# Transformer block: forgetting and stick-breaking attention, then top-four expert feed-forward

A Trainium2 kernel in raw Bass, and a series of changes to it. Each change is traced through the code, then its result is given.

The kernel normalises 512 tokens, runs eight forgetting-attention and eight stick-breaking heads, projects and adds the residual, then routes each token to four of 32 experts and sums and normalises the results. SP streams weights through a ring of 12 slots in SBUF; ScalarE and VectorE split each weight piece into a high and a low part, and TensorE accumulates three products into eight PSUM banks. The expert phase works through 32 items of up to 128 rows and up to 15 overflow items; for each, GPSIMD copies one column of `gtab` or `stab` and issues an indirect DMA that gathers token rows or scatters result rows. Each engine runs its own program, and semaphores, most of whose counts grow through the loops, order the hand-overs of slots, banks and tables.

## The inputs

The reference program's inputs, by name, type and shape:

~~~text
x: float32 [1, 512, 1024]
norm1_g: float32 [1, 1024]
w_in: float32 [1, 1024, 3080]
b_f: float32 [1, 8]
g_fox: float32 [1, 512]
g_sb: float32 [1, 512]
w_out: float32 [1, 1024, 1024]
norm2_g: float32 [1, 1024]
w_router: float32 [1, 1024, 32]
b_router: float32 [1, 32]
w1: float32 [1, 32, 1024, 2048]
b1: float32 [1, 32, 2048]
w2: float32 [1, 32, 1024, 1024]
b2: float32 [1, 32, 1024]
norm_f_g: float32 [1024]
~~~

## The kernel

This version passes the check below. Parts that the changes do not touch are left out, as marked.

~~~python
import concourse.bass as bass
from concourse import mybir
from contextlib import ExitStack
F32 = mybir.dt.float32
F32R = mybir.dt.float32r
BF16 = mybir.dt.bfloat16
I32 = mybir.dt.int32
U32 = mybir.dt.uint32
ACT = mybir.ActivationFunctionType
ALU = mybir.AluOpType
AX = mybir.AxisListType
P = 128
D = 1024
KT = D // P
S = 512
TT = S // P
NH = 8
HD = 64
HW = NH * HD
E = 32
TOPK = 4
FF = D
EPS = 1e-5
LIMIT = 7.0
ALPHA = 1.702
MASKED = -1e30
BANK = 512
SLOT = 2048
SLOTS = 12
PIECE = 1024
STAGES = 4
UNITS = NH * TT
OVER = S * TOPK // P - 1
ITEMS = E + OVER
W_IN_PIECES = 2 * SLOTS
W_OUT_PIECES = KT
MOE0 = W_IN_PIECES + W_OUT_PIECES
OPROJ_PIECES = W_OUT_PIECES
W1P, W2P = 2 * KT, KT
EMPTY = 8192.0
def build(nc, x, norm1_g, w_in, b_f, g_fox, g_sb, w_out, norm2_g, w_router, b_router, w1, b1, w2, b2,
# ... lines 42 to 46 left out
    with ExitStack() as ctx:
        def sb(name, shape, dt=F32):
            return ctx.enter_context(nc.sbuf_tensor(name, shape, dt))
        def sem(name):
            return ctx.enter_context(nc.semaphore(name))
        tn_d = nc.dram_tensor("tn_scratch", (S, D), F32, kind="Internal").ap()
        x2_d = nc.dram_tensor("x2_scratch", (S, D), F32, kind="Internal").ap()
        y_d = nc.dram_tensor("y_scratch", (S * TOPK, D), F32, kind="Internal").ap()
# ... lines 55 to 90 left out
        def slot(z):
            return ring[:, z * SLOT:(z + 1) * SLOT]
# ... lines 93 to 118 left out
        bank = [ctx.enter_context(nc.psum_tensor(f"bank{i}", [P, BANK], F32)) for i in range(8)]
# ... lines 120 to 147 left out
        loga_ready, a_ready, pvs_done = sem("loga_ready"), sem("a_ready"), sem("pvs_done")
        mix_hi, mix_sq, mix_lo = sem("mix_hi"), sem("mix_sq"), sem("mix_lo")
        ssm_done, rm_ready, oproj, x2_add = sem("ssm_done"), sem("rm_ready"), sem("oproj"), sem("x2_add")
        rsm_ready = sem("rsm_ready")
        x2_in, x2_sq, x2_rs, tn_ready = sem("x2_in"), sem("x2_sq"), sem("x2_rs"), sem("tn_ready")
        x2_out, tn_out = sem("x2_out"), sem("tn_out")
        tn_turned, tT_copied, logits_done, lg_copied = (sem(n) for n in ("tn_turned", "tT_copied", "logits_done", "lg_copied"))
        exp4, onehots, counted, slots_ready, tab_mm, tables = (sem(n) for n in ("exp4", "onehots", "counted", "slots_ready", "tab_mm", "tables"))
        bias_hi, bias_lo = sem("bias_hi"), sem("bias_lo")
        gath_zero = sem("gath_zero")
        idx_copied, gathered, x_turned, xT_hi_r, xT_lo_r = (sem(n) for n in ("idx_copied", "gathered", "x_turned", "xT_hi_ready", "xT_lo_ready"))
        sel1_r, sel2_r, sel1_used, clipped, sig_done, act_made = (sem(n) for n in ("sel1_ready", "sel2_ready", "bias1_added", "clipped", "sig_done", "act_made"))
        gs_made, weight_ready = sem("gs_made"), sem("weight_ready")
        a_turned, aT_hi_r, aT_lo_r, y_ready = (sem(n) for n in ("a_turned", "aT_hi_ready", "aT_lo_ready", "y_ready"))
        sidx_copied, scattered, all_scattered = sem("sidx_copied"), sem("scattered"), sem("all_scattered")
        fin_in, fin_sum, fin_sq, fin_rs, fin_ready, out_done = (sem(n) for n in ("fin_in", "fin_sum", "fin_sq", "fin_rs", "fin_ready", "out_done"))
        steps = {n: sem(n + "_steps") for n in ("pool", "act", "dve")}
        count = {n: 0 for n in steps}
        def link(eng, name, ins):
            count[name] += 1
            ins.then_inc(steps[name], 1)
            eng.wait_ge(steps[name], count[name])
        def piece_ap(g):
            if g < W_IN_PIECES:
                return ring[:, g * PIECE:(g + 1) * PIECE]
            h = g - W_IN_PIECES
            return ring[:, 5 * SLOT + h * PIECE:5 * SLOT + (h + 1) * PIECE]
        def moe_slot(c):
            return (c + 9) % SLOTS
        def loads_before(z):
            return 2 if 5 <= z < 9 else 1
        class Run:
            def __init__(self, first, n, base):
                self.first, self.n, self.base = first, n, base
                self.turn0 = (base - MOE0) // (2 * SLOTS)
        MAIN = Run(0, E, MOE0)
        REST = Run(E, OVER, MOE0 + E * (W1P + W2P))
        block = ctx.enter_context(nc.Block())
        @block.sync
        def _(sp):
            for t in range(TT):
                sp.dma_start(xs[t], x_d[t * P:(t + 1) * P, :]).then_inc(x_in, 16)
                if t == 0:
                    sp.dma_start(g1b, norm1_g[0:1, :].partition_broadcast(P)).then_inc(x_in, 16)
            for z in range(SLOTS):
                group, half = z // 2, z % 2
                c0 = group * HW + (NH if group >= 3 else 0)
                sp.dma_start(slot(z).rearrange("p (k n) -> p k n", k=4),
                             w_in_d.rearrange("(k p) n -> p k n", p=P)[:, 4 * half:4 * half + 4, c0:c0 + HW]
                             ).then_inc(full[z], 16)
            for z in range(5, 9):
                sp.wait_ge(split_lo, 2 * z + 2)
                sp.dma_start(slot(z).rearrange("p (k n) -> p k n", k=2),
                             w_out_d.rearrange("(k p) n -> p k n", p=P)[:, 2 * (z - 5):2 * (z - 5) + 2, :]
                             ).then_inc(full[z], 16)
            def load_w1(e, k, z):
                sp.dma_start(slot(z), w1_d[e, k]).then_inc(full[z], 16)
            for c in range(3):
                sp.wait_ge(split_lo, 2 * moe_slot(c) + 2)
                load_w1(0, c, moe_slot(c))
            sp.wait_ge(z_ready, UNITS)
            sp.wait_ge(s_ready, UNITS)
            sp.wait_ge(mix_sq, 2 * NH)
            for t in range(TT):
                sp.dma_start(x2[t], x_d[t * P:(t + 1) * P, :]).then_inc(x2_in, 16)
            sp.dma_start(g2b, norm2_g[0:1, :].partition_broadcast(P)).then_inc(g2_in, 16)
            sp.wait_ge(mix_hi, 2 * NH)
            sp.dma_start(wrt, w_router_d.rearrange("(k p) e -> p k e", p=P)).then_inc(wrt_in, 16)
            sp.dma_start(brt, b_router[0:1, :]).then_inc(wrt_in, 16)
            for c in range(3, 6):
                load_w1(0, c, moe_slot(c))
            for t in range(TT):
                sp.wait_ge(tn_ready, t + 1)
                sp.dma_start(tn_d[t * P:(t + 1) * P, :], tn[t]).then_inc(tn_out, 16)
                sp.dma_start(x2_d[t * P:(t + 1) * P, :], x2[t]).then_inc(x2_out, 16)
            for h in range(2):
                sp.wait_ge(split_lo, MOE0)
                sp.dma_start(slot(7)[32 * h:32 * h + 32, :], b1[0]).then_inc(bias_in, 16)
                sp.dma_start(slot(8)[32 * h:32 * h + 32, 0:D], b2[0]).then_inc(bias_in, 16)
            sp.wait_ge(logits_done, TT)
            load_w1(0, 6, moe_slot(6))
            sp.wait_ge(tables, 1)
            load_w1(0, 7, moe_slot(7))
            def load_body(e_w1, e_w2, c, waits):
                z = (c + 5) % SLOTS
                if waits is not None:
                    sp.wait_ge(split_lo, waits)
                if c < KT:
                    src = w1_d[e_w1, c] if isinstance(e_w1, int) else \
                        w1_d[bass.ds(e_w1, 1), c].rearrange("e p n -> p (e n)")
                    sp.dma_start(slot(z), src).then_inc(full[z], 16)
                else:
                    k = 2 * (c - KT)
                    src = w2_d[e_w2, k:k + 2].rearrange("k p n -> p k n") if isinstance(e_w2, int) else \
                        w2_d[bass.ds(e_w2, 1), k:k + 2].rearrange("e k p n -> p (e k) n")
                    sp.dma_start(slot(z).rearrange("p (k n) -> p k n", k=2), src).then_inc(full[z], 16)
            for c in range(SLOTS):
                if c == 2:
                    sp.wait_ge(bias_lo, 2)
                load_body(1, 0, c, MOE0 if c < 4 else MOE0 + 2 * (c - 4) + 2)
            with sp.Fori(2, E) as t:
                for c in range(SLOTS):
                    load_body(t, t - 1, c, t * 24 + (MOE0 - 30 + 2 * c))
            last = MOE0 + 24 * E - 8
            for c in range(KT, SLOTS):
                sp.wait_ge(split_lo, last + 2 * (c - KT) - 24 + 2)
                z = ((last - MOE0) // 2 + (c - KT) + 9) % SLOTS
                k = 2 * (c - KT)
                sp.dma_start(slot(z).rearrange("p (k n) -> p k n", k=2),
                             w2_d[E - 1, k:k + 2].rearrange("k p n -> p k n")).then_inc(full[z], 16)
            sp.wait_ge(tables, 1)
            n_over = sp.value_load(novi[0:1, 0:1], min_val=0, max_val=OVER)
            with sp.If(n_over > 0):
                def expert(i):
                    return sp.value_load(eidtab[0:1, bass.ds(i, 1)] if not isinstance(i, int) else
                                         eidtab[0:1, i:i + 1], min_val=0, max_val=E - 1)
                e0 = expert(0)
                b = REST.base
                for c in range(KT):
                    z = moe_slot(c)
                    sp.wait_ge(split_lo, b + 2 * c - 24 + 2)
                    sp.dma_start(slot(z), w1_d[bass.ds(e0, 1), c].rearrange("e p n -> p (e n)")).then_inc(full[z], 16)
                with sp.Fori(1, OVER) as t:
# ... lines 271 to 283 left out
            for t in range(TT):
                o = t * 5 * D
                sp.dma_start(ring[:, o:o + D], x2_d[t * P:(t + 1) * P, :]).then_inc(fin_in, 16)
                sp.dma_start(ring[:, o + D:o + 5 * D],
                             y_d.rearrange("(t j) d -> t (j d)", j=TOPK)[t * P:(t + 1) * P, :]).then_inc(fin_in, 16)
            for t in range(TT):
                sp.wait_ge(fin_ready, t + 1)
# ... lines 291 to 293 left out
        @block.gpsimd
        def _(pool):
            pool.dma_start(wfraw[:], w_in_d.rearrange("(k p) n -> p k n", p=P)[:, :, 3 * HW:3 * HW + NH]).then_inc(vec_in, 16)
            pool.dma_start(bfc, b_f.rearrange("a h -> h a"), allow_slow_non_contiguous=True).then_inc(vec_in, 16)
            pool.dma_start(gmix[:, 0:4], g_fox[0].rearrange("(c p) -> p c", p=P), allow_slow_non_contiguous=True).then_inc(vec_in, 16)
            pool.dma_start(gmix[:, 4:8], g_sb[0].rearrange("(c p) -> p c", p=P), allow_slow_non_contiguous=True).then_inc(vec_in, 16)
            def fill(ap, value):
                link(pool, "pool", nc.gpsimd.memset(ap, value))
            def choose(ap, pattern, op, fill_value, base, mult):
                return nc.gpsimd.affine_select(out=ap, in_=ap, pattern=pattern, compare_op=op, fill=fill_value,
                                               base=base, channel_multiplier=mult)
            made = [0]
            def constant(ins):
                made[0] += 1
                ins.then_inc(consts, 1)
                pool.wait_ge(consts, made[0])
            def count_up(ap, pattern, base, mult):
                return nc.gpsimd.iota(ap, pattern, base=base, channel_multiplier=mult,
                                      allow_small_or_imprecise_dtypes=True)
            fill(identF[:], 0.0)
            constant(choose(identF[:], [[-1, P]], ALU.not_equal, 1.0, 0, 1))
            constant(nc.gpsimd.memset(epsc, EPS))
            fill(identB[:], 0.0)
            constant(choose(identB[:], [[-1, P]], ALU.not_equal, 1.0, 0, 1))
            fill(maskF[:], 0.0)
            constant(choose(maskF[:], [[-1, P]], ALU.is_ge, MASKED, 0, 1))
            fill(maskS[:], 0.0)
            constant(choose(maskS[:], [[1, P]], ALU.is_gt, MASKED, 0, -1))
            fill(neg_tri[:], -1.0)
            constant(choose(neg_tri[:], [[-1, P]], ALU.is_ge, 0.0, 0, 1))
            constant(nc.gpsimd.memset(neg_one[:], -1.0))
            fill(before[:], 1.0)
            constant(choose(before[:], [[1, P]], ALU.is_gt, 0.0, 0, -1))
            constant(nc.gpsimd.memset(ones[:], 1.0))
            constant(count_up(iotas[:], [[1, P]], 0, 0))
            constant(count_up(cols[0:32, 62:63], [[0, 1]], 0, 1))
            constant(count_up(cols[32:64, 62:63], [[0, 1]], 0, 1))
            constant(count_up(row1, [[TOPK * P, TT], [1, TOPK]], 1, TOPK))
            pool.wait_ge(split_lo, 10)
            fill(sel8, 0.0)
            constant(choose(sel8, [[-1, NH], [0, P]], ALU.not_equal, 1.0, 0, 1))
            def gather(i):
                if not (isinstance(i, int) and i == 0):
                    pool.wait_ge(x_turned, i)
                nc.gpsimd.tensor_copy(gidx[:], gtab[:, i:i + 1] if isinstance(i, int) else gtab[:, bass.ds(i, 1)]
                                      ).then_inc(idx_copied, 1)
                pool.wait_ge(idx_copied, i + 1)
                nc.gpsimd.indirect_dma_start(out=gath, out_offset=None, in_=tn_d[:, :],
                                             in_offset=bass.IndirectOffsetOnAxis(ap=gidx[:, 0:1], axis=0),
                                             bounds_check=S - 1, oob_is_err=False).then_inc(gathered, 16)
            def scatter(i):
                pool.wait_ge(y_ready, i + 1)
                nc.gpsimd.tensor_copy(sidx[:], stab[:, i:i + 1] if isinstance(i, int) else stab[:, bass.ds(i, 1)]
                                      ).then_inc(sidx_copied, 1)
                pool.wait_ge(sidx_copied, i + 1)
                nc.gpsimd.indirect_dma_start(out=y_d[:, :], out_offset=bass.IndirectOffsetOnAxis(ap=sidx[:, 0:1], axis=0),
                                             in_=yout, in_offset=None,
                                             bounds_check=S * TOPK - 1, oob_is_err=False).then_inc(scattered, 16)
                pool.wait_ge(scattered, i * 16 + 16)
            pool.wait_ge(tn_out, 16 * TT)
            pool.wait_ge(logits_done, TT)
            nc.gpsimd.memset(gath, 0.0).then_inc(gath_zero, 1)
            pool.wait_ge(gath_zero, 1)
            pool.wait_ge(tables, 1)
            for i in range(3):
                gather(i)
            with pool.Fori(2, E - 1) as i:
                scatter(i - 2)
                gather(i + 1)
            for i in range(E - 3, E):
                scatter(i)
            n_over = pool.value_load(novi[0:1, 0:1], min_val=0, max_val=OVER)
            with pool.If(n_over > 0):
                gather(E)
                gather(E + 1)
                with pool.Fori(E + 1, ITEMS - 1) as i:
                    gather(i + 1)
                    scatter(i - 1)
                for i in range(ITEMS - 2, ITEMS):
                    scatter(i)
            nc.gpsimd.memset(gidx[:], 0).then_inc(all_scattered, 1)
        @block.scalar
        def _(act):
            def hi(dst, src, wait_full, wait_used):
                if wait_full is not None:
                    act.wait_ge(*wait_full)
                if wait_used is not None:
                    act.wait_ge(used, wait_used)
                nc.scalar.copy(dst, src).then_inc(split_hi, 1)
            def hi_early(g):
                z = g // 2 if g < W_IN_PIECES else 5 + (g - W_IN_PIECES) // 2
                hi(stage_hi[:, g % STAGES, :], piece_ap(g),
                   (full[z], 16 if g < W_IN_PIECES else 32) if g % 2 == 0 else None,
                   g - STAGES + 1 if STAGES <= g < W_IN_PIECES + STAGES else None)
            for t in range(TT):
                act.wait_ge(x_in, 16 * (TT + 1))
                nc.scalar.activation(sqjunk, xs[t], ACT.Square, accum_out=ss1[:, t:t + 1]).then_inc(h_sq, 1)
                act.wait_ge(h_sq, t + 1)
            act.wait_ge(consts, 2)
# ... lines 393 to 403 left out
            def qk_evac(group):
                tile0 = {0: 0, 1: 4, 3: 8, 4: 12}[group]
                act.wait_ge(used, 4 * group + 4)
                for c in range(4):
                    nc.scalar.activation(qk[:, tile0 + c, :], bank[4 * (group % 2) + c][:], ACT.Copy,
                                         scale=HD ** -0.5 if group in (0, 3) else 1.0).then_inc(qk_copied, 1)
# ... lines 410 to 420 left out
            def sb_exp(u):
                n = (u % TT + 1) * P
                act.wait_ge(loga_ready, u + 1)
                if u >= 2:
                    act.wait_ge(pvs_done, u - 1)
                nc.scalar.activation(abuf[:, u % 2, 0:n], bank[3 + u % 3][:, 0:n], ACT.Exp).then_inc(a_ready, 1)
            def mix_evac(n):
                half = slice(64 * (n % 2), 64 * (n % 2) + 64)
                for kind, b, done in ((0, 6, pvf_done), (1, 7, pvs_done)):
                    act.wait_ge(done, TT * (n + 1))
                    c = 4 * kind + n // 2
                    nc.scalar.activation(hT_hi[half, c, :], bank[b][half, :], ACT.Copy,
                                         scale=gmix[half, c:c + 1]).then_inc(mix_hi, 1)
                    nc.scalar.activation(qk[half, 8 * kind + n // 2, :], bank[b][half, :], ACT.Square).then_inc(mix_sq, 1)
            for u in range(UNITS + 2):
                if u < UNITS:
# ... lines 437 to 480 left out
            def hi_moe(j, z, turns, used_at):
                h = j % 2
                hi(stage_hi[:, j % STAGES, :], slot(z)[:, h * PIECE:(h + 1) * PIECE],
                   (full[z], turns) if h == 0 else None, used_at)
            def x_evac(t):
                act.wait_ge(x_turned, t + 1)
                for h in range(2):
                    nc.scalar.copy(xT_hi[:, 4 * h:4 * h + 4, :], bank[6 + h][:].rearrange("p (k t) -> p k t", k=4)).then_inc(xT_hi_r, 1)
            def a_evac(t):
                act.wait_ge(a_turned, t + 1)
                for h in range(2):
                    nc.scalar.copy(aT_hi[:, 4 * h:4 * h + 4, :], bank[6 + h][:].rearrange("p (k t) -> p k t", k=4)).then_inc(aT_hi_r, 1)
            def sigmoid(t):
                act.wait_ge(clipped, 2 * t + 1)
                act.wait_ge(act_made, t)
                nc.scalar.activation(sig, glu, ACT.Sigmoid, scale=ALPHA).then_inc(sig_done, 1)
            def y_evac(t, used_at):
                act.wait_ge(used, used_at)
                act.wait_ge(scattered, t * 16)
                act.wait_ge(weight_ready, t + 1)
                for h in range(2):
                    ins = nc.scalar.activation(yout[:, h * BANK:(h + 1) * BANK], bank[4 + h][:], ACT.Copy,
                                               scale=wcol[:])
                ins.then_inc(y_ready, 1)
            def run_items(run):
                q0, n, b, T0 = run.first, run.n, run.base, run.turn0
                ub = b - OPROJ_PIECES
                def turns(z, k):
                    return 16 * (loads_before(z) + k)
# ... lines 510 to 517 left out
                x_evac(q0 + 1)
                def body(r, first=False, last=False):
                    t = r + q0
                    for j in range(W1P + W2P):
# ... lines 522 to 544 left out
            run_items(MAIN)
            act.wait_ge(tables, 1)
            n_over = act.value_load(novi[0:1, 0:1], min_val=0, max_val=OVER)
            with act.If(n_over > 0):
# ... lines 549 to 556 left out
        def _(dve):
            def chained(ins):
                link(dve, "dve", ins)
            def lo(dst, src, hi_ap, g1):
                dve.wait_ge(split_hi, g1)
                nc.vector.tensor_tensor(dst, src, hi_ap.bitcast(F32), ALU.subtract).then_inc(split_lo, 1)
            def lo_early(g):
                lo(stage_lo[:, g % STAGES, :], piece_ap(g), stage_hi[:, g % STAGES, :], g + 1)
# ... lines 565 to 568 left out
                                               op0=ALU.mult, op1=ALU.mult).then_inc(h_norm, 1)
            dve.wait_ge(f_split, 1)
            nc.vector.tensor_tensor(wfr[:, 1, :], wfraw[:].rearrange("p k h -> p (k h)"), wfr[:, 0, :].bitcast(F32),
                                    ALU.subtract).then_inc(f_split, 1)
            for j in range(2 * TT):
                t, h = j // 2, j % 2
                dve.wait_ge(h_hi, j + 1)
                a = (slice(None), slice(4 * h, 4 * h + 4), slice(t * P, (t + 1) * P))
                nc.vector.tensor_tensor(hT_lo[a], bank[4 + j % 4][:].rearrange("p (k t) -> p k t", k=4),
                                        hT_hi[a].bitcast(F32), ALU.subtract).then_inc(h_lo, 1)
                if j == 3:
                    for g in range(STAGES):
                        lo_early(g)
            def v_evac(group):
                dve.wait_ge(used, 4 * group + 4)
                for t in range(TT):
                    o = 0 if group == 2 else HW
                    nc.vector.tensor_copy(vbuf[:, t, o:o + HW], bank[4 * (group % 2) + t][:]).then_inc(v_copied, 1)
            for group in range(6):
                for g in range(4 * (group + 1), 4 * (group + 2)):
                    if g < W_IN_PIECES:
                        lo_early(g)
                if group in (2, 5):
                    v_evac(group)
            dve.wait_ge(f_mm, 1)
            dve.wait_ge(consts, 14)
            fu, m = csum, spbuf[0:NH, 0:S]
            nc.vector.tensor_scalar(fu, bank[0][0:NH, :], bfc, None, ALU.add).then_inc(f_steps, 1)
            dve.wait_ge(f_steps, 1)
            nc.vector.scalar_tensor_tensor(out=negc, in0=fu, scalar=-1.0, in1=fu, op0=ALU.mult, op1=ALU.min).then_inc(f_steps, 1)
            chained(nc.vector.tensor_scalar(m, fu, -1.0, 0.0, ALU.mult, ALU.max))
            dve.wait_ge(f_steps, 4)
            nc.vector.tensor_tensor_scan(fu, m, negc, 0.0, ALU.add, ALU.add).then_inc(negc_ready, 1)
            def sp_ap(u):
                i = u % TT
                o = 1280 * (u // TT % 2) + P * i * (i + 1) // 2
                return spbuf[:, o:o + P * (i + 1)]
            def mix_lo_part(n):
                half = slice(64 * (n % 2), 64 * (n % 2) + 64)
                for kind in range(2):
                    c = 4 * kind + n // 2
                    dve.wait_ge(mix_sq, 2 * n + kind + 1)
                    nc.vector.scalar_tensor_tensor(out=hT_lo[half, c, :], in0=bank[6 + kind][half, :],
                                                   scalar=gmix[half, c:c + 1], in1=hT_hi[half, c, :].bitcast(F32),
                                                   op0=ALU.mult, op1=ALU.subtract).then_inc(mix_lo, 1)
            for u in range(UNITS + 2):
                if u < UNITS:
                    n = (u % TT + 1) * P
                    dve.wait_ge(s_ready, u + 1)
                    if u >= 2:
                        dve.wait_ge(neg_ready, u - 1)
                    chained(nc.vector.tensor_reduce(smax[:, u % 2:u % 2 + 1], bank[u % 2][:, 0:n], AX.X, ALU.max))
                    if u >= 2:
                        dve.wait_ge(p_ready, u - 1)
                    nc.vector.tensor_scalar(negmax[:, u % 2:u % 2 + 1], smax[:, u % 2:u % 2 + 1], -1.0, None, ALU.mult).then_inc(neg_ready, 1)
                if 1 <= u <= UNITS:
                    v = u - 1
                    n = (v % TT + 1) * P
                    dve.wait_ge(p_ready, v + 1)
                    chained(nc.vector.reciprocal(rinv[:, v % 2:v % 2 + 1], rsum[:, v % 2:v % 2 + 1]))
                    nc.vector.tensor_scalar(pbuf[:, v % 2, 0:n], pbuf[:, v % 2, 0:n], rinv[:, v % 2:v % 2 + 1], None,
                                            ALU.mult).then_inc(ps_ready, 1)
                    dve.wait_ge(ln_ready, v + 1)
                    if v >= 8:
                        dve.wait_ge(loga_ready, TT * (v // TT - 1))
                    nc.vector.scalar_tensor_tensor(out=sp_ap(v), in0=bank[3 + v % 3][:, 0:n], scalar=0.0,
                                                   in1=lbuf[:, v % 2, 0:n], op0=ALU.max, op1=ALU.add).then_inc(sp_ready, 1)
                    dve.wait_ge(pt_turned, v + 1)
                    if v >= 2:
                        dve.wait_ge(pvf_done, v - 1)
                    nc.vector.tensor_copy(ptbuf[:, v % 2, 0:n], bank[2][:, 0:n]).then_inc(pt_ready, 1)
                if u >= 5 and (u - 5) % TT == 0:
                    mix_lo_part((u - 5) // TT)
            for g in range(W_IN_PIECES, W_IN_PIECES + 4):
                lo_early(g)
            dve.wait_ge(rsm_ready, 1)
            chained(nc.vector.reciprocal(rm, rsm))
            dve.wait_ge(x2_in, 16 * TT)
            for half in range(2):
                for j in range(8):
                    t, h = j // 2, j % 2
                    dve.wait_ge(oproj, 8 * half + j + 1)
                    if half:
# ... lines 652 to 664 left out
            def part(o, n):
                return rt[:, o:o + n]
# ... lines 667 to 672 left out
            M = part(736, 128)
# ... lines 674 to 694 left out
            v84 = v8.rearrange("p (t k) -> p t k", k=8)
            w44 = w4.rearrange("p (t k) -> p t k", k=TOPK)
            nc.vector.tensor_tensor(w44, v84[:, :, 0:4], v84[:, :, 0:1].to_broadcast([P, TT, TOPK]), ALU.subtract).then_inc(exp4, 1)
            chained(nc.vector.tensor_copy(kf.rearrange("p (t k) -> p t k", k=TOPK),
                                          i8.rearrange("p (t k) -> p t k", k=8)[:, :, 0:4]))
            iota_e = iotas[:, 0:E]
            chained(nc.vector.tensor_tensor(oh, iota_e.unsqueeze(1).to_broadcast([P, 16, E]),
                                            kf.unsqueeze(2).to_broadcast([P, 16, E]), ALU.is_equal))
            nc.vector.tensor_reduce(M.rearrange("p (t e) -> p t e", e=E),
                                    oh.rearrange("p (t k) e -> p t e k", k=TOPK), AX.X, ALU.add).then_inc(onehots, 1)
            dve.wait_ge(bias_hi, 2)
            nc.vector.tensor_tensor(bias1[32:64, :], slot(7)[32:64, :], bias1[32:64, :].bitcast(F32), ALU.subtract).then_inc(bias_lo, 1)
# ... lines 707 to 723 left out
            chained(nc.vector.tensor_tensor(item, item, jj, ALU.add))
            pick = spbuf[:, 2048:2560].rearrange("p (t k e) -> p t k e", t=TT, k=TOPK)
            oh4 = oh.rearrange("p (t k) e -> p t k e", k=TOPK)
            for src, dst in ((item, item_k), (slt, slot_k)):
                for t in range(TT):
                    chained(nc.vector.tensor_tensor(pick[:, t], oh4[:, t], src[:, t * E:(t + 1) * E].unsqueeze(1).to_broadcast([P, TOPK, E]), ALU.mult))
                chained(nc.vector.tensor_reduce(dst.rearrange("p (t k) -> p t k", k=TOPK), pick, AX.X, ALU.add))
            dve.wait_ge(exp4, 2)
            chained(nc.vector.tensor_reduce(sumw, w44, AX.X, ALU.add))
            chained(nc.vector.reciprocal(sumw, sumw))
            chained(nc.vector.tensor_tensor(w44, w44, sumw.unsqueeze(2).to_broadcast([P, TT, TOPK]), ALU.mult))
            chained(nc.vector.tensor_tensor(ohslot, iotas[:].unsqueeze(1).to_broadcast([P, 16, P]),
                                            slot_k.unsqueeze(2).to_broadcast([P, 16, P]), ALU.is_equal))
# ... lines 737 to 754 left out
            chained(nc.vector.tensor_scalar(seltab[:], eidx[0:64, :], pmod, None, ALU.is_equal))
            dve.wait_ge(tab_mm, 1)
            chained(nc.vector.tensor_copy(wtab[:], bank[5][:, 256 + ITEMS:256 + 2 * ITEMS]))
            chained(nc.vector.tensor_scalar(tmp, bank[5][:, 256:256 + ITEMS], 0.0, EMPTY, ALU.is_equal, ALU.mult))
            chained(nc.vector.scalar_tensor_tensor(out=tmp2, in0=bank[5][:, 256:256 + ITEMS], scalar=-1.0, in1=tmp,
                                                   op0=ALU.add, op1=ALU.add))
            chained(nc.vector.tensor_copy(stab[:], tmp2))
            nc.vector.tensor_scalar(gtab[:], stab[:], 2, None, ALU.arith_shift_right).then_inc(tables, 1)
            def lo_moe(j, z, at):
                h = j % 2
                lo(stage_lo[:, j % STAGES, :], slot(z)[:, h * PIECE:(h + 1) * PIECE], stage_hi[:, j % STAGES, :], at)
            def turned_lo(dst_lo, dst_hi, ready, done, t):
                for h in range(2):
                    dve.wait_ge(ready, t * 2 + (h + 1))
                    nc.vector.tensor_tensor(dst_lo[:, 4 * h:4 * h + 4, :], bank[6 + h][:].rearrange("p (k t) -> p k t", k=4),
                                            dst_hi[:, 4 * h:4 * h + 4, :].bitcast(F32), ALU.subtract).then_inc(done, 1)
            def at_col(tab, i, rows=P):
                return tab[0:rows, i:i + 1] if isinstance(i, int) else tab[0:rows, bass.ds(i, 1)]
            def select1(i):
                dve.wait_ge(sel1_used, i)
                nc.vector.tensor_copy(sel1, at_col(seltab, i, 64).to_broadcast([64, P])).then_inc(sel1_r, 1)
            def select2(i, used_at):
                dve.wait_ge(used, used_at)
                nc.vector.tensor_copy(sel2, at_col(seltab, i, 64).to_broadcast([64, P])).then_inc(sel2_r, 1)
            def weights(i):
                dve.wait_ge(y_ready, i)
                nc.vector.tensor_copy(wcol[:], at_col(wtab, i)).then_inc(weight_ready, 1)
            def clip(t, part_, used_at):
                if part_ == 0:
                    dve.wait_ge(used, used_at)
                    dve.wait_ge(act_made, t)
                    for h in range(2):
                        ins = nc.vector.tensor_scalar(glu[:, h * BANK:(h + 1) * BANK], bank[h][:], LIMIT, None, ALU.min)
                else:
                    dve.wait_ge(a_turned, t)
                    for h in range(2):
                        ins = nc.vector.tensor_scalar(lin[:, h * BANK:(h + 1) * BANK], bank[2 + h][:], LIMIT, -LIMIT,
                                                      ALU.min, ALU.max)
                ins.then_inc(clipped, 1)
            def gated(t):
                dve.wait_ge(sig_done, t + 1)
                nc.vector.tensor_tensor(sig, sig, glu, ALU.mult).then_inc(gs_made, 1)
                dve.wait_ge(gs_made, t + 1)
                dve.wait_ge(clipped, t * 2 + 2)
                nc.vector.scalar_tensor_tensor(out=lin, in0=lin, scalar=1.0, in1=sig, op0=ALU.add, op1=ALU.mult).then_inc(act_made, 1)
            def run_items(run):
# ... lines 801 to 813 left out
                turned_lo(xT_lo, xT_hi, xT_hi_r, xT_lo_r, q0 + 1)
                def body(r, first=False, last=False):
                    t = r + q0
                    for j in range(W1P + W2P):
# ... lines 818 to 851 left out
            for t in range(TT):
                o = t * 5 * D
                dve.wait_ge(fin_in, 32 * TT)
                acc = ring[:, o:o + D]
                for j in range(TOPK):
                    nc.vector.tensor_tensor(acc, acc, ring[:, o + (j + 1) * D:o + (j + 2) * D], ALU.add).then_inc(fin_sum, 1)
                    dve.wait_ge(fin_sum, 4 * t + j + 1)
# ... lines 859 to 865 left out
        def _(pe):
            def three(dst, w_hi, w_lo, m_hi, m_lo, start, stop):
                pe.matmul(dst, w_hi, m_hi, start=start, stop=False)
                pe.matmul(dst, w_hi, m_lo, start=False, stop=False)
                return pe.matmul(dst, w_lo, m_hi, start=False, stop=stop)
            pe.wait_ge(consts, 1)
            for j in range(2 * TT):
# ... lines 873 to 911 left out
            def scores(u):
                n, i = u // TT, u % TT
                half = slice(64 * (n % 2), 64 * (n % 2) + 64)
                dst = bank[u % 2][:, 0:(i + 1) * P]
                if u >= 2:
                    pe.wait_ge(p_ready, u - 1)
                pe.matmul(bank[u % 2][:, i * P:(i + 1) * P], identB[:], maskF[:], start=True, stop=False, skip_group_check=True)
                pe.matmul(dst, qk[half, n // 2, i * P:(i + 1) * P], qk[half, 4 + n // 2, 0:(i + 1) * P], start=False,
                          stop=False, skip_group_check=True)
                pe.matmul(dst, sel8[:, n, :], csum[:, 0:(i + 1) * P], start=False, stop=True,
                          skip_group_check=True).then_inc(s_ready, 1)
            def z_scores(u):
                n, j = u // TT, TT - 1 - u % TT
                half = slice(64 * (n % 2), 64 * (n % 2) + 64)
                b = bank[3 + u % 3]
                if u >= 3:
                    pe.wait_ge(a_ready, u - 2)
                pe.matmul(b[:, 0:P], identB[:], maskS[:], start=True, stop=False, skip_group_check=True)
                pe.matmul(b[:, 0:S - j * P], qk[half, 12 + n // 2, j * P:(j + 1) * P], qk[half, 8 + n // 2, j * P:S],
                          start=False, stop=True, skip_group_check=True).then_inc(z_ready, 1)
            def turn_p(u):
                i = u % TT
                pe.wait_ge(ps_ready, u + 1)
                if u >= 1:
                    pe.wait_ge(pt_ready, u)
                for kb in range(i + 1):
                    mm = pe.transpose(bank[2][:, kb * P:(kb + 1) * P], pbuf[:, u % 2, kb * P:(kb + 1) * P], identF[:])
                mm.then_inc(pt_turned, 1)
            def log_a(u):
                i = u % TT
                b = bank[3 + u % 3]
                pe.wait_ge(sp_ready, u + 1)
                for v in range(u - i, u + 1):
                    o = 1280 * (u // TT % 2) + P * (v % TT) * (v % TT + 1) // 2
                    w = P * (v % TT + 1)
                    mm = pe.matmul(b[:, (i + 1) * P - w:(i + 1) * P], (neg_tri if v == u else neg_one)[:], spbuf[:, o:o + w],
                                   start=False, stop=v == u, skip_group_check=True)
                mm.then_inc(loga_ready, 1)
            def pv_fox(u):
                n, i = u // TT, u % TT
                half = slice(64 * (n % 2), 64 * (n % 2) + 64)
                pe.wait_ge(pt_ready, u + 1)
                if i == 0 and n >= 2:
                    pe.wait_ge(mix_lo, 2 * (n - 1))
                    pe.wait_ge(mix_sq, 2 * (n - 1))
                for kb in range(i + 1):
                    mm = pe.matmul(bank[6][half, i * P:(i + 1) * P], vbuf[:, kb, n * HD:(n + 1) * HD],
                                   ptbuf[:, u % 2, kb * P:(kb + 1) * P], start=kb == 0, stop=kb == i)
                mm.then_inc(pvf_done, 1)
            def pv_stick(u):
                n, i = u // TT, u % TT
                j = TT - 1 - i
                half = slice(64 * (n % 2), 64 * (n % 2) + 64)
                pe.wait_ge(a_ready, u + 1)
                pe.matmul(bank[7][half, j * P:S], vbuf[:, j, HW + n * HD:HW + (n + 1) * HD], abuf[:, u % 2, 0:(i + 1) * P],
                          start=i == 0, stop=i == TT - 1, skip_group_check=True).then_inc(pvs_done, 1)
# ... lines 968 to 971 left out
            for u in range(UNITS + 2):
# ... lines 973 to 978 left out
                if u >= 2:
                    pv_fox(u - 2)
                    pv_stick(u - 2)
            pe.wait_ge(mix_sq, 2 * NH)
            pe.wait_ge(mix_lo, 2 * NH)
            for kind in range(2):
                for t in range(TT):
                    for c in range(4):
                        mm = pe.matmul(bank[0][:, 4 * kind + t:4 * kind + t + 1], qk[:, 8 * kind + c, t * P:(t + 1) * P],
                                       ones[:, 0:1], start=c == 0, stop=c == 3)
            mm.then_inc(ssm_done, 1)
# ... lines 990 to 1007 left out
            for t in range(TT):
# ... lines 1009 to 1016 left out
                for k in range(KT):
                    pe.matmul(bank[4][:, t * E:(t + 1) * E], tT[:, k, :], wrt[:, k, :], start=k == 0, stop=False)
                pe.matmul(bank[4][:, t * E:(t + 1) * E], ones[0:1, :], brt, start=False, stop=True).then_inc(logits_done, 1)
            pe.wait_ge(onehots, 1)
            M = rt[:, 736:864]
# ... lines 1022 to 1029 left out
            for a in range(16):
                mm = pe.matmul(bank[5][:, 256:256 + 2 * ITEMS], ohslot[:, a, :], payload[:, a].rearrange("p c n -> p (c n)"),
                               start=a == 0, stop=a == 15)
            mm.then_inc(tab_mm, 1)
            def turn_x(t):
                pe.wait_ge(gathered, t * 16 + 16)
                for k in range(KT):
                    mm = pe.transpose(bank[6 + k // 4][:, k % 4 * P:(k % 4 + 1) * P], gath[:, k * P:(k + 1) * P], identF[:])
                mm.then_inc(x_turned, 1)
            def turn_a(t):
                pe.wait_ge(act_made, t + 1)
                for k in range(KT):
                    mm = pe.transpose(bank[6 + k // 4][:, k % 4 * P:(k % 4 + 1) * P], lin[:, k * P:(k + 1) * P], identF[:])
                mm.then_inc(a_turned, 1)
            def bias_1(t):
                pe.wait_ge(sel1_r, t + 1)
                pe.wait_ge(clipped, t * 2)
                for c in range(4):
                    mm = pe.matmul(bank[c][:], sel1, bias1[:, c * BANK:(c + 1) * BANK], start=True, stop=False)
                mm.then_inc(sel1_used, 1)
            def bias_2(t):
                pe.wait_ge(sel2_r, t + 1)
                pe.wait_ge(y_ready, t)
                for c in range(2):
                    pe.matmul(bank[4 + c][:], sel2, bias2[:, c * BANK:(c + 1) * BANK], start=True, stop=False)
            def multiply(j, at, T_hi, T_lo, k, b0, stop):
                pe.wait_ge(split_lo, at)
                for (w, m) in ((T_hi, stage_hi), (T_hi, stage_lo), (T_lo, stage_hi)):
                    for h in range(2):
                        mm = pe.matmul(bank[b0 + h][:], w[:, k, :], m[:, j % STAGES, h * BANK:(h + 1) * BANK],
                                       start=False, stop=stop and w is T_lo)
                mm.then_inc(used, 1)
            def run_items(run):
# ... lines 1063 to 1068 left out
                turn_x(q0 + 1)
                def body(r, last=False):
                    t = r + q0
                    bias_1(t)
# ... lines 1073 to 1093 left out
            run_items(MAIN)
            pe.wait_ge(tables, 1)
            n_over = pe.value_load(novi[0:1, 0:1], min_val=0, max_val=OVER)
            with pe.If(n_over > 0):
                run_items(REST)
_INS = ["x", "norm1_g", "w_in", "b_f", "g_fox", "g_sb", "w_out", "norm2_g", "w_router", "b_router",
        "w1", "b1", "w2", "b2", "norm_f_g"]
def kernel(**inputs):
    import numpy as np
    import concourse.bacc as bacc
    from concourse.bass_utils import run_bass_kernel_spmd
    nc = bacc.Bacc("TRN2", target_bir_lowering=False, num_devices=1)
    arrays, args = {}, []
    for name in _INS:
        a = np.ascontiguousarray(inputs[name])
        arrays[f"in_{name}"] = a
        args.append(nc.dram_tensor(f"in_{name}", a.shape, mybir.dt.from_np(a.dtype), kind="ExternalInput").ap())
    out = nc.dram_tensor("out", (1, S, D), F32, kind="ExternalOutput").ap()
# ... lines 1112 to 1115 left out
~~~

## The check

Each version is built for the chip and then run in the instruction-level simulator with its race detector on. The run must end, and the outputs must be finite and agree with the reference within bounds. A version can fail by a data race (a PSUM bank conflict among them), a semaphore race, a deadlock, NaN or inf, wrong values, a read of memory that it has not written, or a refusal by the build. The simulator fills memory that was never written with NaN and refuses most reads of bytes that still belong to an earlier tile.

## Change 1, to the kernel above

~~~diff
--- before.py
+++ after.py
@@ -226,7 +226,7 @@
                 sp.dma_start(slot(8)[32 * h:32 * h + 32, 0:D], b2[0]).then_inc(bias_in, 16)
             sp.wait_ge(logits_done, TT)
             load_w1(0, 6, moe_slot(6))
-            sp.wait_ge(tables, 1)
+            sp.wait_ge(tab_mm, 1)
             load_w1(0, 7, moe_slot(7))
             def load_body(e_w1, e_w2, c, waits):
                 z = (c + 5) % SLOTS
@@ -607,7 +607,7 @@
                 half = slice(64 * (n % 2), 64 * (n % 2) + 64)
                 for kind in range(2):
                     c = 4 * kind + n // 2
-                    dve.wait_ge(mix_sq, 2 * n + kind + 1)
+                    dve.wait_ge(mix_hi, 2 * n + kind + 1)
                     nc.vector.scalar_tensor_tensor(out=hT_lo[half, c, :], in0=bank[6 + kind][half, :],
                                                    scalar=gmix[half, c:c + 1], in1=hT_hi[half, c, :].bitcast(F32),
                                                    op0=ALU.mult, op1=ALU.subtract).then_inc(mix_lo, 1)
~~~

SP now waits on `tab_mm` instead of `tables` before `load_w1(0, 7, moe_slot(7))`, and `mix_lo_part` waits on `mix_hi` instead of `mix_sq` with the same count. Two things are to be checked: whether every access to the earlier contents of `slot(4)` is over once `tab_mm` reaches 1, and whether `mix_lo_part`'s read of `bank[6 + kind]` stays apart from `mix_evac`'s `ACT.Square` read of that bank.

`moe_slot(7)` is (7 + 9) % 12 = 4, so the load writes ring columns 8192 to 10239. PE raises `tab_mm` after 16 matmuls into `bank[5]`; DVE raises `tables` later, with the write of `gtab[:]`. The load gives up its order behind that DVE work. SP reaches it after `sp.wait_ge(logits_done, TT)`, and PE makes the logits after `pe.wait_ge(mix_lo, 2 * NH)`, so whatever this exposes comes after the other place.

For each kind, `mix_evac(n)` issues an `ACT.Copy` read of `bank[b][half, :]` that raises `mix_hi`, then an `ACT.Square` read of the same half that raises `mix_sq`. At n = 0, kind 0, the awaited count is 1, and `mix_hi` reaches 1 when the Copy completes, with the Square yet to finish. That covers `hT_hi` but not the bank.

DVE then reads `bank[6 + kind][half, :]`, partitions 0 to 63 of bank 6, unordered against the Square. The Trainium skill's "PSUM — Partial Sum Buffer" counts two engines reading one bank and quadrant together as a collision, so this is a race on the chip too.

Verdict: it fails with a data race.

Result: the version failed with a data race.

~~~text
PsumBankConflict: PSUM bank conflict (core 0): DVE READ(bank6) and the earlier Activation READ(bank6) both use PSUM bank 6, partitions 0-31, and nothing orders them: the earlier instruction is Activation instruction #87 and engine DVE is only synchronized with Activation instructions through #86. Two engines may not access one 2048-byte PSUM bank within the same 32-partition quadrant at the same time, reads included and whether or not their bytes overlap (here partitions 0-63 on Activation and 0-63 on DVE): the bank is one single-ported RAM per partition and the hardware does not arbitrate. On trn2 the NEFF runs to completion and NRT reports TRAINIUM_NC_ERROR_TYPE_PSUM_COLLISION (NRT_EXEC_COMPLETED_WITH_ERR, code 1004), a colliding read can return corrupted data and a colliding Activation or DVE write is mostly dropped; measured for every pairing of a PE write, an Activation read or write and a DVE read or write in one block, clean across quadrants and across banks. Order the two with a semaphore wait, or put them on different banks. (neuron-cc's scheduler fences such pairs, in a pass concourse does not run; Tile serializes the accesses to each PSUM bank.)
[cut]
~~~

## Change 2, to the kernel above

~~~diff
--- before.py
+++ after.py
@@ -332,12 +332,15 @@
             pool.wait_ge(split_lo, 10)
             fill(sel8, 0.0)
             constant(choose(sel8, [[-1, NH], [0, P]], ALU.not_equal, 1.0, 0, 1))
+            bound, zero = pool.alloc_register("bound"), pool.alloc_register("nought")
+            pool.reg_mov(zero, 0)
             def gather(i):
                 if not (isinstance(i, int) and i == 0):
                     pool.wait_ge(x_turned, i)
                 nc.gpsimd.tensor_copy(gidx[:], gtab[:, i:i + 1] if isinstance(i, int) else gtab[:, bass.ds(i, 1)]
                                       ).then_inc(idx_copied, 1)
                 pool.wait_ge(idx_copied, i + 1)
+                pool.wait_ge(tables, 1)
                 nc.gpsimd.indirect_dma_start(out=gath, out_offset=None, in_=tn_d[:, :],
                                              in_offset=bass.IndirectOffsetOnAxis(ap=gidx[:, 0:1], axis=0),
                                              bounds_check=S - 1, oob_is_err=False).then_inc(gathered, 16)
@@ -346,9 +349,10 @@
                 nc.gpsimd.tensor_copy(sidx[:], stab[:, i:i + 1] if isinstance(i, int) else stab[:, bass.ds(i, 1)]
                                       ).then_inc(sidx_copied, 1)
                 pool.wait_ge(sidx_copied, i + 1)
+                pool.reg_add(bound, zero, S * TOPK - 1)
                 nc.gpsimd.indirect_dma_start(out=y_d[:, :], out_offset=bass.IndirectOffsetOnAxis(ap=sidx[:, 0:1], axis=0),
                                              in_=yout, in_offset=None,
-                                             bounds_check=S * TOPK - 1, oob_is_err=False).then_inc(scattered, 16)
+                                             bounds_check=bound, oob_is_err=False).then_inc(scattered, 16)
                 pool.wait_ge(scattered, i * 16 + 16)
             pool.wait_ge(tn_out, 16 * TT)
             pool.wait_ge(logits_done, TT)
~~~

`gather` gains a wait on `tables` before its indirect DMA, and `scatter` takes its `bounds_check` from a register `bound`, set by `reg_add` just before the DMA. Two things are to be checked: whether `bound` holds `S * TOPK - 1` at every indirect DMA of `scatter`, inside the `Fori` loops as outside, and whether `tables` reaches 1 without depending on any `gather`.

`pool.reg_mov(zero, 0)` runs once, ahead of every loop, and the Pool block, printed whole, writes `zero` nowhere else. `pool.reg_add(bound, zero, S * TOPK - 1)` belongs to the body of `scatter`, directly before the DMA. It therefore executes on each trip of `pool.Fori(2, E - 1)` and `pool.Fori(E + 1, ITEMS - 1)`, and in the straight-line calls. Each time it stores 512 * 4 - 1 = 2047, so no trip can meet another value. `y_d` has 2048 rows, all admitted; an empty entry is -1 + 8192 = 8191 and is skipped under `oob_is_err=False`, as with the constant.

DVE raises `tables` once, on the write of `gtab[:]`. Pool's own `pool.wait_ge(tables, 1)` stands before `for i in range(3):`, so Pool has seen the count 1 before the first `gather` begins. The wait inside `gather` asks for that same count and passes at once in all 47 possible calls. No `gather` is needed to raise `tables`, and the DMA stays behind `pool.wait_ge(idx_copied, i + 1)`.

Verdict: it passes the check.

Result: the version passed the check.

## Change 3, on top of change 2

~~~diff
--- before.py
+++ after.py
@@ -340,19 +340,19 @@
                 nc.gpsimd.tensor_copy(gidx[:], gtab[:, i:i + 1] if isinstance(i, int) else gtab[:, bass.ds(i, 1)]
                                       ).then_inc(idx_copied, 1)
                 pool.wait_ge(idx_copied, i + 1)
-                pool.wait_ge(tables, 1)
+                pool.reg_add(bound, zero, S - 1)
                 nc.gpsimd.indirect_dma_start(out=gath, out_offset=None, in_=tn_d[:, :],
                                              in_offset=bass.IndirectOffsetOnAxis(ap=gidx[:, 0:1], axis=0),
-                                             bounds_check=S - 1, oob_is_err=False).then_inc(gathered, 16)
+                                             bounds_check=bound, oob_is_err=False).then_inc(gathered, 16)
             def scatter(i):
                 pool.wait_ge(y_ready, i + 1)
                 nc.gpsimd.tensor_copy(sidx[:], stab[:, i:i + 1] if isinstance(i, int) else stab[:, bass.ds(i, 1)]
                                       ).then_inc(sidx_copied, 1)
+                pool.wait_ge(tables, 1)
                 pool.wait_ge(sidx_copied, i + 1)
-                pool.reg_add(bound, zero, S * TOPK - 1)
                 nc.gpsimd.indirect_dma_start(out=y_d[:, :], out_offset=bass.IndirectOffsetOnAxis(ap=sidx[:, 0:1], axis=0),
                                              in_=yout, in_offset=None,
-                                             bounds_check=bound, oob_is_err=False).then_inc(scattered, 16)
+                                             bounds_check=S * TOPK - 1, oob_is_err=False).then_inc(scattered, 16)
                 pool.wait_ge(scattered, i * 16 + 16)
             pool.wait_ge(tn_out, 16 * TT)
             pool.wait_ge(logits_done, TT)
~~~

The register `bound` moves from `scatter` to `gather`, where it is set to `S - 1`, and the wait on `tables` moves from `gather` to `scatter`, before the one on `sidx_copied`. Two things are to be checked: whether every read of `gtab` and `stab` on Pool follows a wait on `tables`, and whether `bound` holds `S - 1` at every indirect DMA of `gather`.

DVE writes `stab[:]` through `chained`, which makes DVE wait for that write to complete, then writes `gtab[:]` and raises `tables` on it. A count of 1 therefore covers both tables. Pool executes `pool.wait_ge(tables, 1)` before `for i in range(3):`, and every call of `gather` and `scatter` comes later in Pool's program. The wait that moves stands behind the index copy in either function, so it never guarded the read of its own call. Every read of `gtab` and `stab` on Pool is ordered by the early wait, and the moved one passes at once.

`pool.reg_add(bound, zero, S - 1)` now precedes the DMA inside `gather`, and `zero` holds 0 from the single `reg_mov`. Each call, in a `Fori` body or outside, stores 511 right before the DMA reads it. `scatter` takes the constant 2047 and leaves `bound` alone. `tn_d` has rows 0 to 511, and an empty entry of `gtab` is 8191 >> 2 = 2047, above 511 and skipped.

Verdict: it passes the check.

Result: the version passed the check.

## Change 4, on top of change 3

~~~diff
--- before.py
+++ after.py
@@ -348,7 +348,6 @@
                 pool.wait_ge(y_ready, i + 1)
                 nc.gpsimd.tensor_copy(sidx[:], stab[:, i:i + 1] if isinstance(i, int) else stab[:, bass.ds(i, 1)]
                                       ).then_inc(sidx_copied, 1)
-                pool.wait_ge(tables, 1)
                 pool.wait_ge(sidx_copied, i + 1)
                 nc.gpsimd.indirect_dma_start(out=y_d[:, :], out_offset=bass.IndirectOffsetOnAxis(ap=sidx[:, 0:1], axis=0),
                                              in_=yout, in_offset=None,
~~~

The wait on `tables` in `scatter`, between the copy into `sidx` and the wait on `sidx_copied`, is removed. Two things are to be checked: whether a wait that remains on Pool orders every read of `stab` in `scatter` after the DVE writes it, and whether `sidx_copied` by itself orders the indirect DMA after the copy into `sidx`.

`scatter` reads `stab` in the copy into `sidx[:]`, and the removed wait stood after that copy, so it did not order this call's read. DVE completes `stab[:]` through `chained` before it writes `gtab[:]`, the instruction that raises `tables`. Pool waits with `pool.wait_ge(tables, 1)` ahead of `for i in range(3):`, and the first scatter, i - 2 = 0 in `pool.Fori(2, E - 1)`, follows those gathers in the same program. That one wait covers all 32 scatters of the main run and the 15 of the overflow.

The copy carries `.then_inc(sidx_copied, 1)`, and before call i the count is i, since each earlier call added one. `pool.wait_ge(sidx_copied, i + 1)` therefore passes only when this copy completes. The Trainium skill's "GPSIMD Engine Reference" states that a Pool instruction completes when all eight cores are done and its writes have landed in SBUF. The indirect DMA, issued after this wait, finds all 128 indices in place without any help from `tables`.

Verdict: it passes the check.

Result: the version passed the check.
